# A change to a kernel

A Trainium2 kernel in Tile. Each change is traced through the code before it is run; then its result is given, and at the end why.

## The inputs

From the reference program:

~~~python
D_MODEL = 2048
BATCH = 1
SEQ = 512
DEPTH = 2
HEAD_DIM = 128
RET_HEADS = 6
RET_W = RET_HEADS * HEAD_DIM
RET_CHUNK = 128
DIFF_HEADS = 4
DIFF_QK = HEAD_DIM // 2
DIFF_W = DIFF_HEADS * HEAD_DIM
Q_BLOCK = 128
LRU_W = 768
LRU_BLOCKS = 8
LRU_BW = LRU_W // LRU_BLOCKS
CONV_W = 4
LRU_C = 8.0
D_MIX = RET_W + DIFF_W + LRU_W
SPLIT_SIZES = (RET_W, RET_W, RET_W, RET_W,
               DIFF_W, DIFF_W, DIFF_W, DIFF_W,
               LRU_W, LRU_W)
D_IN = sum(SPLIT_SIZES)
ROPE_THETA = 10000.0
EPS = 1e-6
kernel_name = "hybrid_retention_diffattn_rglru_block"
_drawn_inputs = setup_inputs
def setup_inputs(seed: int = 0) -> dict:
    key = jax.random.key(seed)
    ks = jax.random.split(key, 20)
    f32 = jnp.float32
    x = jax.random.normal(ks[0], (BATCH, SEQ, D_MODEL), f32)
    positions = jnp.broadcast_to(jnp.arange(SEQ, dtype=jnp.int32), (BATCH, SEQ))
    pre_norm_g = 1.0 + 0.05 * jax.random.normal(ks[1], (DEPTH, D_MODEL), f32)
    w_in = jax.random.normal(ks[2], (DEPTH, D_MODEL, D_IN), f32) * (D_MODEL ** -0.5)
    diff_lambda_q1 = 0.1 * jax.random.normal(ks[3], (DEPTH, DIFF_QK), f32)
    diff_lambda_k1 = 0.1 * jax.random.normal(ks[4], (DEPTH, DIFF_QK), f32)
    diff_lambda_q2 = 0.1 * jax.random.normal(ks[5], (DEPTH, DIFF_QK), f32)
    diff_lambda_k2 = 0.1 * jax.random.normal(ks[6], (DEPTH, DIFF_QK), f32)
    diff_subln_g = 1.0 + 0.05 * jax.random.normal(ks[7], (DEPTH, HEAD_DIM), f32)
    lru_conv_w = jax.random.normal(ks[8], (DEPTH, CONV_W, LRU_W), f32) * (CONV_W ** -0.5)
    lru_conv_b = 0.01 * jax.random.normal(ks[9], (DEPTH, LRU_W), f32)
    lru_wa = jax.random.normal(ks[10], (DEPTH, LRU_BLOCKS, LRU_BW, LRU_BW), f32) * (LRU_BW ** -0.5)
    lru_ba = 0.01 * jax.random.normal(ks[11], (DEPTH, LRU_W), f32)
    lru_wx = jax.random.normal(ks[12], (DEPTH, LRU_BLOCKS, LRU_BW, LRU_BW), f32) * (LRU_BW ** -0.5)
    lru_bx = 0.01 * jax.random.normal(ks[13], (DEPTH, LRU_W), f32)
    u = jax.random.uniform(ks[14], (DEPTH, LRU_W), f32, minval=0.9, maxval=0.999)
    s = u ** (1.0 / LRU_C)
    lru_lambda = jnp.log(s) - jnp.log1p(-s)
    w_out = jax.random.normal(ks[15], (DEPTH, D_MIX, D_MODEL), f32) * (D_MIX ** -0.5)
    post_norm_g = 1.0 + 0.05 * jax.random.normal(ks[16], (DEPTH, D_MODEL), f32)
    return {"x": x, "positions": positions, "pre_norm_g": pre_norm_g, "w_in": w_in,
            "diff_lambda_q1": diff_lambda_q1, "diff_lambda_k1": diff_lambda_k1,
            "diff_lambda_q2": diff_lambda_q2, "diff_lambda_k2": diff_lambda_k2,
            "diff_subln_g": diff_subln_g, "lru_conv_w": lru_conv_w, "lru_conv_b": lru_conv_b,
            "lru_wa": lru_wa, "lru_ba": lru_ba, "lru_wx": lru_wx, "lru_bx": lru_bx,
            "lru_lambda": lru_lambda, "w_out": w_out, "post_norm_g": post_norm_g}
def setup_inputs(seed=0):
    import zlib
    import numpy as np
    out = dict(_drawn_inputs(seed))
    spreads = {}
    factors = {'lru_ba': 49.682, 'lru_bx': 29.224}
    for name, (base, spread) in spreads.items():
        noise = np.random.default_rng([zlib.crc32(name.encode()), seed]).standard_normal(out[name].shape)
        drawn = base * np.exp(spread * noise) if base else spread * noise
        out[name] = __import__('jax').numpy.asarray(drawn.astype(out[name].dtype))
    for name, factor in factors.items():
        out[name] = (out[name] * factor).astype(out[name].dtype)
    return out
~~~

## The kernel

This version passes the check below.

~~~python
import math
from collections import deque
from itertools import chain
from contextlib import ExitStack
from fractions import Fraction
import numpy as np
import concourse.bass as bass
import concourse.tile as tile
from concourse import mybir
from concourse._compat import with_exitstack
F32 = mybir.dt.float32
F32R = mybir.dt.float32r
I32 = mybir.dt.int32
BF16 = mybir.dt.bfloat16
AF = mybir.ActivationFunctionType
ALU = mybir.AluOpType
AX = mybir.AxisListType
PSUM = bass.MemoryType.PSUM
DRAM = bass.MemoryType.DRAM
P = 128
DM = 2048
S = 512
DEPTH = 2
NK = DM // P
NT = S // P
D_IN = 6656
D_MIX = 2048
RET_H = 6
DIFF_H = 4
LRU_W = 768
LRU_T = LRU_W // P
BW = 96
EPS = 1e-6
NU = 77
WBUFS = 3
NWARM = 8
HP = 300
XLEAD = {0: 0, 1: 1, 2: 2, 4: 3, 5: 4, 6: 5}
C_RQ, C_RV, C_RG, C_DQ, C_DK, C_DV, C_DG, C_LX = 0, 1536, 2304, 3072, 3584, 4096, 4608, 5120
PP_G, PP_CW, PP_CB, PP_BA, PP_BX, PP_LAM, PP_SUB, PP_SB, PP_N = 0, 16, 40, 46, 52, 58, 64, 65, 69
CP_INV, CP_SGN, CP_KW, CP_KD, CP_G1, CP_G2, CP_N = 0, 1, 2, 8, 14, 20, 26
CM_ID, CM_RET, CM_DIFF, CM_N = 0, 128, 256, 768
_INV_RET = [
    1065353216, 1063071321, 1061099790, 1059396409, 1057924709, 1056341746, 1054144565, 1052246229,
    1050606087, 1049189025, 1047353397, 1045237791, 1043409929, 1041830679, 1040466226, 1038387316,
    1036350251, 1034590252, 1033069632, 1031712886, 1029442674, 1027481237, 1025786578, 1024322413,
    1022704600, 1020518671, 1018630055, 1016998312, 1015588504, 1013719326, 1011614550, 1009796049,
    1008224885, 1006867417, 1004756202, 1002729568, 1000978578, 999465745, 998072996, 995814407,
    993863012, 992177030, 990720361, 989067887, 986893149, 985014201, 983390812, 981988222,
    980085658, 977991660, 976182470, 974619350, 973268833, 971125476, 969109218, 967367195,
    965862107, 964433539, 962186513, 960245111, 958567761, 957118550, 955431585, 953267991,
]
_INV_DIFF = [
    1065353216, 1061157137, 1058010522, 1054337179, 1050798235, 1047712803, 1043732615, 1040747895,
    1036831949, 1033475085, 1030116802, 1026341397, 1023510243, 1019364175, 1016180025, 1012562930,
    1008981770, 1005959600, 1001931932, 998911607, 995049016, 991652109, 988353832, 984533390,
    981668463, 977573004, 974350870, 970790693, 967166816, 964208661, 960132947, 957076594,
]
def _pieces(scale, bits, count):
    rest = Fraction(62831853071795864769252867665590057683943387987502, 10 ** 49) * scale
    unit = Fraction(2) ** int(rest).bit_length()
    out = []
    for _ in range(count):
        unit /= 2 ** bits
        q = rest // unit * unit
        rest -= q
        out.append(float(q))
    return out
class Pass:
    def __init__(self, form, wsrc, kts, banks, act, evac, defer=False):
        self.form, self.wsrc, self.kts = form, wsrc, kts
        self.banks, self.act, self.evac, self.defer = banks, act, evac, defer
@with_exitstack
def tile_hybrid_trunk(ctx, tc, x, xt, pos, ppar, lamqk, w_in, gw, w_out, postg, cp, cm, out):
    nc = tc.nc
    V, A, G, T = nc.vector, nc.scalar, nc.gpsimd, nc.tensor
    ctx.enter_context(tc.manual_schedule(engines={mybir.EngineType.SP}))
    const = ctx.enter_context(tc.tile_pool(name="const", bufs=1))
    up = ctx.enter_context(tc.tile_pool(name="up", bufs=NU))
    wp = ctx.enter_context(tc.tile_pool(name="wp", bufs=WBUFS))
    tp = ctx.enter_context(tc.tile_pool(name="tp", bufs=8))
    pb = ctx.enter_context(tc.tile_pool(name="pb", bufs=4, space=PSUM))
    pm = ctx.enter_context(tc.tile_pool(name="pm", bufs=3, space=PSUM))
    pa = ctx.enter_context(tc.tile_pool(name="pa", bufs=1, space=PSUM))
    dp = ctx.enter_context(tc.tile_pool(name="dp", bufs=1, space=DRAM))
    uid = [0]
    def nm(s):
        uid[0] += 1
        return f"{s}_{uid[0]}"
    def U(s, dt=F32):
        return up.tile([P, S], dt, tag="u", name=nm(s))
    def tiny(s, n):
        t = tp.tile([P, 32], F32, tag="tiny", name=nm(s))
        return t[:, :n]
    def SM(s):
        return pm.tile([P, S], F32, tag="sm", name=nm(s))
    x2 = x.rearrange("b s d -> (b s) d")
    out2 = out.rearrange("b s d -> (b s) d")
    xs = dp.tile([S, DM], F32, name="xs")
    cmt = const.tile([P, CM_N], F32, name="cmt")
    cpt = const.tile([P, CP_N], F32, name="cpt")
    ident = cmt[:, CM_ID:CM_ID + P]
    mret = cmt[:, CM_RET:CM_RET + P]
    pp = []
    for l in range(DEPTH):
        pp.append(const.tile([P, PP_N], F32, name=f"pp{l}"))
    nc.scalar.dma_start(pp[0], ppar[0])
    mhalf = const.tile([P, 8], F32, name="mhalf")
    G.memset(mhalf, -0.5)
    ones = const.tile([P, 1], F32, name="ones")
    G.memset(ones, 1.0)
    A.activation(ones, ones, AF.Identity)
    passes = []
    chunk_list = []
    chunk_tiles = {}
    loaded = [0]
    last_copy = [None]
    def load_chunk(i):
        p, c = chunk_list[i]
        raw = wp.tile([P, 2, S], F32, tag="raw", name=nm("raw"))
        hi = wp.tile([P, 2, S], F32R, tag="whi", name=nm("whi"))
        lo = wp.tile([P, 2, S], F32R, tag="wlo", name=nm("wlo"))
        src = p.wsrc[c].rearrange("p (k c) -> p k c", k=2)
        for a, b in (((0, 1), (1, 2)) if i == 0 else ((0, 2),)):
            if i == 0:
                load_xt(a)
            nc.sync.dma_start(raw[:, a:b, :], src[:, a:b, :])
            last_copy[0] = A.copy(hi[:, a:b, :], raw[:, a:b, :])
            V.tensor_tensor(lo[:, a:b, :], raw[:, a:b, :], hi[:, a:b, :], op=ALU.subtract)
        chunk_tiles[i] = (hi, lo)
    def ensure(i):
        while loaded[0] <= min(i, len(chunk_list) - 1):
            with tc.high_priority(HP):
                load_chunk(loaded[0])
            loaded[0] += 1
    side = deque()
    def pump(n=1):
        for _ in range(n):
            for g in list(side)[:2]:
                try:
                    next(g)
                except StopIteration:
                    side.remove(g)
    def drain():
        while side:
            pump()
    cbase = [0]
    def run_pass(p):
        nb = len(p.banks)
        ps = {b: pb.tile([P, S], F32, tag="big", name=nm("big")) for b in p.banks}
        nch = len(p.kts) // 2
        base = cbase[0]
        cbase[0] += nch
        cnt = {b: 0 for b in p.banks}
        total = len(p.kts) * 3
        def mm(c, b):
            hi, lo = chunk_tiles[base + c]
            for kk in range(2):
                ah, al = p.act[p.kts[2 * c + kk]]
                for wt, at in ((hi, ah), (hi, al), (lo, ah)):
                    if p.form == "A":
                        lhsT, rhs = wt[:, kk, b * P:(b + 1) * P], at
                    else:
                        lhsT, rhs = at[:, b * P:(b + 1) * P], wt[:, kk, :]
                    T.matmul(ps[b], lhsT=lhsT, rhs=rhs, start=(cnt[b] == 0), stop=(cnt[b] == total - 1))
                    cnt[b] += 1
            if cnt[b] == total:
                with tc.high_priority(HP):
                    p.evac(b, ps[b])
        order = []
        rest = 0
        if p.defer:
            order += [(c, b) for c in range(2) for b in p.banks[:2]]
            order += [(c, b) for b in p.banks[2:] for c in range(2)]
            rest = 2
        tail = nch - (2 if nb == 4 else 3)
        for c in range(rest, tail):
            order += [(c, b) for b in p.banks]
        for b in p.banks:
            order += [(c, b) for c in range(tail, nch)]
        for n, (c, b) in enumerate(order):
            ensure(base + max(c, n // nb) + 2)
            mm(c, b)
            if n % 2 == 1:
                pump()
        for c in range(nch):
            del chunk_tiles[base + c]
    cos_r = const.tile([P, S], F32, name="cos_r")
    sin_r = const.tile([P, S], F32, name="sin_r")
    cos_d = const.tile([P, S], F32, name="cos_d")
    sin_d = const.tile([P, S], F32, name="sin_d")
    magic = 12582912.0
    def tables():
        pi_ = U("posi", I32)
        nc.sync.dma_start(pi_, pos.rearrange("b s -> (b s)").partition_broadcast(P))
        nc.sync.dma_start(cpt, cp)
        nc.sync.dma_start(pp[1], ppar[1])
        r = U("ang")
        V.tensor_copy(r, pi_)
        V.tensor_scalar(r, r, cpt[:, CP_INV:CP_INV + 1], None, op0=ALU.mult)
        yield
        tau = 2.0 * math.pi
        def turns(src, unit):
            k = U("turn")
            V.tensor_scalar(k, src, 1.0 / unit, magic, op0=ALU.mult, op1=ALU.add)
            V.tensor_scalar(k, k, -magic, None, op0=ALU.add)
            return k
        def take(k, piece):
            V.scalar_tensor_tensor(r, k, -piece, r, op0=ALU.mult, op1=ALU.add)
        pA = _pieces(32768, 10, 6)
        pB = _pieces(1, 8, 6)
        pC = _pieces(1, 16, 3)
        k1 = turns(r, tau * 32768)
        take(k1, pA[0])
        take(k1, pA[1])
        yield
        k2 = turns(r, tau)
        take(k2, pB[0])
        take(k2, pB[1])
        take(k1, pA[2])
        yield
        k3 = turns(r, tau)
        take(k3, pC[0])
        take(k2, pB[2])
        take(k1, pA[3])
        yield
        k4 = turns(r, tau)
        take(k4, pC[0])
        take(k4, pC[1])
        take(k3, pC[1])
        yield
        for k, q in ((k2, pB[3]), (k1, pA[4]), (k2, pB[4]), (k1, pA[5]), (k2, pB[5]), (k3, pC[2]), (k4, pC[2])):
            take(k, q)
        lim = 3.1415925
        V.tensor_scalar(r, r, lim, -lim, op0=ALU.min, op1=ALU.max)
        yield
        rc = U("rc")
        V.scalar_tensor_tensor(rc, r, -1.0, r, op0=ALU.mult, op1=ALU.max)
        V.tensor_scalar(rc, rc, -1.0, math.pi / 2, op0=ALU.mult, op1=ALU.add)
        yield
        for _ in range(8):
            yield
        sg = cpt[64:128, CP_SGN:CP_SGN + 1]
        with tc.issue_after(last_copy[0].ins):
            A.activation(sin_r[0:64, :], r[0:64, :], AF.Sin)
            A.activation(sin_r[64:128, :], r[0:64, :], AF.Sin, scale=-1.0)
            A.activation(cos_r[0:64, :], rc[0:64, :], AF.Sin)
            A.activation(cos_r[64:128, :], rc[0:64, :], AF.Sin)
            A.activation(sin_d[0:64, :], r[64:128, :], AF.Sin, scale=sg)
            A.activation(sin_d[64:128, :], r[64:128, :], AF.Sin, scale=sg)
            A.activation(cos_d[0:64, :], rc[64:128, :], AF.Sin)
            A.activation(cos_d[64:128, :], rc[64:128, :], AF.Sin)
        yield
    ssx = const.tile([P, NT, 4], F32, name="ssx")
    ssy = const.tile([P, NT, 4], F32, name="ssy")
    rstd = const.tile([P, NT], F32, name="rstd")
    junk = const.tile([P, S], F32, name="junk")
    lamneg = const.tile([P, DEPTH], F32, name="lamneg")
    lruc = const.tile([P, DEPTH, LRU_T], F32, name="lruc")
    subg = const.tile([P, DEPTH], F32, name="subg")
    def rsqrt_mean(dst, src, n, w):
        t = tiny("ms", w)
        V.tensor_scalar(t, src, 1.0 / n, EPS, op0=ALU.mult, op1=ALU.add)
        G.tensor_tensor(dst, t, mhalf[:, :w], op=ALU.pow)
    def layer_params(l):
        lam_init = 0.8 - 0.6 * math.exp(-0.3 * l)
        lq = U("lq")
        nc.sync.dma_start(lq[:, :256], lamqk[l].partition_broadcast(P))
        d = tiny("dots", 2)
        for j in range(2):
            V.tensor_tensor(lq[:, 256 + 64 * j:320 + 64 * j], lq[:, 128 * j:128 * j + 64],
                            lq[:, 128 * j + 64:128 * j + 128], op=ALU.mult)
            V.tensor_reduce(d[:, j:j + 1], lq[:, 256 + 64 * j:320 + 64 * j], op=ALU.add, axis=AX.X)
        yield
        two = tiny("two", 8)
        V.memset(two, 2.0)
        log2e = 1.4426950408889634
        V.tensor_scalar(d, d, log2e, None, op0=ALU.mult)
        e = tiny("e", 2)
        G.tensor_tensor(e, two[:, :2], d, op=ALU.pow)
        yield
        V.tensor_tensor(lamneg[:, l:l + 1], e[:, 1:2], e[:, 0:1], op=ALU.subtract)
        V.tensor_scalar(lamneg[:, l:l + 1], lamneg[:, l:l + 1], -lam_init, None, op0=ALU.add)
        V.tensor_scalar(subg[:, l:l + 1], pp[l][:, PP_SUB:PP_SUB + 1], 1.0 - lam_init, None, op0=ALU.mult)
        lam = pp[l][:, PP_LAM:PP_LAM + LRU_T]
        na = tiny("na", LRU_T)
        V.tensor_scalar(na, lam, -1.0, None, op0=ALU.mult)
        V.tensor_tensor(na, na, lam, op=ALU.min)
        V.tensor_scalar(na, na, log2e, None, op0=ALU.mult)
        u = tiny("u", LRU_T)
        G.tensor_tensor(u, two[:, :LRU_T], na, op=ALU.pow)
        yield
        den = tiny("den", LRU_T)
        V.tensor_scalar(den, u, 2.0, None, op0=ALU.add)
        V.reciprocal(den, den)
        V.tensor_tensor(u, u, den, op=ALU.mult)
        s2 = tiny("s2", LRU_T)
        V.tensor_tensor(s2, u, u, op=ALU.mult)
        acc = tiny("acc", LRU_T)
        V.tensor_scalar(acc, s2, 1.0 / 19, 1.0 / 17, op0=ALU.mult, op1=ALU.add)
        for n in (15, 13, 11, 9, 7, 5, 3, 1):
            V.tensor_tensor(acc, acc, s2, op=ALU.mult)
            V.tensor_scalar(acc, acc, 1.0 / n, None, op0=ALU.add)
        V.tensor_tensor(acc, acc, u, op=ALU.mult)
        mn = tiny("mn", LRU_T)
        V.tensor_scalar(mn, lam, 0.0, None, op0=ALU.min)
        V.scalar_tensor_tensor(acc, acc, -2.0, mn, op0=ALU.mult, op1=ALU.add)
        V.tensor_scalar(lruc[:, l, :], acc, 8.0, None, op0=ALU.mult)
        yield
    def layer_rstd(st):
        ss = tiny("ss", NT)
        V.tensor_reduce(ss, ssx, op=ALU.add, axis=AX.X)
        rsqrt_mean(rstd, ss, DM, NT)
        yield
        ps = SM("rsb")
        for tb in range(NT):
            rb = tp.tile([P, P], F32, tag="rb", name=nm("rb"), bufs=2)
            V.tensor_copy(rb, rstd[:, tb:tb + 1].to_broadcast([P, P]))
            T.transpose(ps[:, tb * P:(tb + 1) * P], rb, ident)
        st["rsb"] = U("rsb")
        V.tensor_copy(st["rsb"], ps)
        yield
    def rope(st, raw, dst, key, kind):
        t2 = U("rt2")
        if kind == "ret":
            V.tensor_tensor(t2[64:128, :], raw[0:64, :], sin_r[0:64, :], op=ALU.mult)
            V.tensor_tensor(t2[0:64, :], raw[64:128, :], sin_r[64:128, :], op=ALU.mult)
            G.tensor_tensor(raw, raw, cos_r, op=ALU.mult)
        else:
            for a, b in ((0, 32), (32, 0), (64, 96), (96, 64)):
                V.tensor_tensor(t2[b:b + 32, :], raw[a:a + 32, :], sin_d[a:a + 32, :], op=ALU.mult)
            G.tensor_tensor(raw, raw, cos_d, op=ALU.mult)
        G.tensor_tensor(raw, raw, t2, op=ALU.add)
        dst[key] = raw
        yield
    def evac_rope(st, ps, dst, key, kind):
        raw = U("qk")
        V.tensor_tensor(raw, ps, st["rsb"], op=ALU.mult)
        side.append(rope(st, raw, dst, key, kind))
    def diff_attention(l, st):
        dq, dk, dv = st["dq"], st["dk"], st["dv"]
        st["dod"] = {}
        units = [(i, h) for i in range(NT) for h in range(DIFF_H)]
        s0s, s1s, wts, accs, pws = {}, {}, {}, {}, {}
        def stage_a(i, h):
            n = (i + 1) * P
            if h == 0:
                s0s[i] = tiny("s0", 4)
                s1s[i] = tiny("s1", 4)
            mx = tiny("mx", 2)
            prob = []
            sc = []
            for c in range(2):
                ps = SM("sc")
                sc.append(ps)
                T.matmul(ps[:, :n], lhsT=dq[h][c * 64:(c + 1) * 64, i * P:(i + 1) * P],
                         rhs=dk[h][c * 64:(c + 1) * 64, :n], start=True, stop=True)
            for c in range(2):
                V.tensor_tensor_reduce(out=sc[c][:, :n], in0=sc[c][:, :n],
                                       in1=cmt[:, CM_DIFF + S - n:CM_DIFF + S], scale=1.0, scalar=-3e38,
                                       op0=ALU.add, op1=ALU.max, accum_out=mx[:, c:c + 1])
            V.tensor_scalar(mx, mx, -0.125, None, op0=ALU.mult)
            for c, sums in ((0, s0s[i]), (1, s1s[i])):
                p = U("pr")
                A.activation(p[:, :n], sc[c][:, :n], AF.Exp, bias=mx[:, c:c + 1], scale=0.125,
                             accum_out=sums[:, h:h + 1])
                prob.append(p)
            cc = tiny("cc", 1)
            V.reciprocal(cc, s1s[i][:, h:h + 1])
            V.scalar_tensor_tensor(cc, cc, lamneg[:, l:l + 1], s0s[i][:, h:h + 1], op0=ALU.mult, op1=ALU.mult)
            V.scalar_tensor_tensor(prob[0][:, :n], prob[1][:, :n], cc, prob[0][:, :n], op0=ALU.mult, op1=ALU.add)
            pws[i, h] = prob[0]
        def stage_b(i, h):
            n = (i + 1) * P
            w = pws.pop((i, h))
            ps = SM("wT")
            for kb in range(i + 1):
                T.transpose(ps[:, kb * P:(kb + 1) * P], w[:, kb * P:(kb + 1) * P], ident)
            wt = U("wT")
            A.copy(wt[:, :n], ps[:, :n])
            wts[i, h] = wt
        def stage_c(i, h):
            if h == 0:
                accs[i] = pa.tile([P, S], F32, tag="acc", name=nm("acc"))
            wt = wts.pop((i, h))
            for kb in range(i + 1):
                T.matmul(accs[i][:, h * P:(h + 1) * P], lhsT=wt[:, kb * P:(kb + 1) * P],
                         rhs=dv[kb][:, h * P:(h + 1) * P], start=(kb == 0), stop=(kb == i))
            if h == DIFF_H - 1:
                o = U("dod")
                V.tensor_copy(o, accs[i])
                sq = U("dsq")
                A.activation(sq, accs[i], AF.Square)
                ss = tiny("dss", 4)
                V.tensor_reduce(ss, sq.rearrange("p (h e) -> p h e", h=DIFF_H), op=ALU.add, axis=AX.X)
                r0 = tiny("r0", 4)
                V.reciprocal(r0, s0s[i])
                V.tensor_tensor(ss, ss, r0, op=ALU.mult)
                V.tensor_tensor(ss, ss, r0, op=ALU.mult)
                f = tiny("df", 4)
                rsqrt_mean(f, ss, P, 4)
                V.tensor_tensor(f, f, r0, op=ALU.mult)
                o3 = o.rearrange("p (h e) -> p h e", h=DIFF_H)
                V.tensor_tensor(o3, o3, f[:, :, None].to_broadcast([P, DIFF_H, P]), op=ALU.mult)
                st["dod"][i] = o
        for n in range(len(units) + 2):
            if n < len(units):
                stage_a(*units[n])
            if 0 <= n - 1 < len(units):
                stage_b(*units[n - 1])
            if 0 <= n - 2 < len(units):
                stage_c(*units[n - 2])
            yield
            if units[min(n, 15)][0] >= 2:
                yield
    def evac_dv(st):
        def f(tb, ps):
            t = U("dv")
            A.activation(t, ps, AF.Identity, scale=rstd[:, tb:tb + 1])
            st["dv"][tb] = t
        return f
    def silu_gate(ps, tb, width, name):
        s = U(name)
        A.activation(s[:, :width], ps, AF.Sigmoid, scale=rstd[:, tb:tb + 1])
        return s
    def evac_dg(st):
        def f(tb, ps):
            s = silu_gate(ps, tb, S, "dgs")
            V.scalar_tensor_tensor(s, ps, rstd[:, tb:tb + 1], s, op0=ALU.mult, op1=ALU.mult)
            st["dg"][tb] = s
        return f
    def diff_final(l, st):
        for tb in range(NT):
            V.tensor_tensor(st["dod"][tb], st["dod"][tb], st["dg"][tb], op=ALU.mult)
        yield
        for h in range(DIFF_H):
            ps = SM("dT")
            for tb in range(NT):
                T.transpose(ps[:, tb * P:(tb + 1) * P], st["dod"][tb][:, h * P:(h + 1) * P], ident)
            hi, lo = U("mhi", F32R), U("mlo", F32R)
            A.activation(hi, ps, AF.Identity, scale=subg[:, l:l + 1])
            V.scalar_tensor_tensor(lo, ps, subg[:, l:l + 1], hi, op0=ALU.mult, op1=ALU.subtract)
            st["mix"][6 + h] = (hi, lo)
            yield
    def lru_half(l, st, hf):
        pr = pp[l]
        wts = []
        for g in range(2):
            raw, hi, lo = U("gwr"), U("gwh", F32R), U("gwl", F32R)
            nw = 4 * BW
            nc.sync.dma_start(raw[:BW, :nw], gw[l, hf, g])
            A.copy(hi[:BW, :nw], raw[:BW, :nw])
            V.tensor_tensor(lo[:BW, :nw], raw[:BW, :nw], hi[:BW, :nw], op=ALU.subtract)
            wts.append((hi, lo))
        yield
        xc, xh, xl = [], [], []
        x4h, x4l = U("x4h", F32R), U("x4l", F32R)
        for j in range(3):
            t = 3 * hf + j
            lx = st["lx"][t]
            cw = [pr[:, PP_CW + 4 * t + q:PP_CW + 4 * t + q + 1] for q in range(4)]
            c = U("xc")
            V.tensor_scalar(c, lx, cw[3], pr[:, PP_CB + t:PP_CB + t + 1], op0=ALU.mult, op1=ALU.add)
            for q in (2, 1, 0):
                d = 3 - q
                V.scalar_tensor_tensor(c[:, d:], lx[:, :S - d], cw[q], c[:, d:], op0=ALU.mult, op1=ALU.add)
            h = U("xh", F32R)
            A.copy(h, c)
            A.copy(x4h[32 * j:32 * j + 32, :], c[BW:P, :])
            lo = U("xl", F32R)
            V.tensor_tensor(lo[:BW, :], c[:BW, :], h[:BW, :], op=ALU.subtract)
            V.tensor_tensor(x4l[32 * j:32 * j + 32, :], c[BW:P, :], h[BW:P, :], op=ALU.subtract)
            xc.append(c), xh.append(h), xl.append(lo)
            yield
        xh.append(x4h), xl.append(x4l)
        gates = [[U("gt") for _ in range(3)] for _ in range(2)]
        for g in range(2):
            wh, wl = wts[g]
            for b in range(4):
                ps = SM("gate")
                cols = slice(b * BW, (b + 1) * BW)
                for n, (wt, at) in enumerate(((wh, xh[b]), (wh, xl[b]), (wl, xh[b]))):
                    T.matmul(ps[:BW, :], lhsT=wt[:BW, cols], rhs=at[:BW, :], start=(n == 0), stop=(n == 2))
                if b < 3:
                    bcol = (PP_BA, PP_BX)[g] + 3 * hf + b
                    A.activation(gates[g][b][:BW, :], ps[:BW, :], AF.Sigmoid, bias=pr[:BW, bcol:bcol + 1])
                else:
                    bcol = PP_SB + 2 * g + hf
                    for j in range(3):
                        A.activation(gates[g][j][BW:P, :], ps[32 * j:32 * j + 32, :], AF.Sigmoid,
                                     bias=pr[32 * j:32 * j + 32, bcol:bcol + 1])
                yield
        for j in range(3):
            G.tensor_tensor(gates[1][j], gates[1][j], xc[j], op=ALU.mult)
        nms, as_ = [], []
        for j in range(3):
            t = 3 * hf + j
            c = lruc[:, l, t:t + 1]
            a = U("la")
            A.activation(a, gates[0][j], AF.Exp, scale=c)
            th = U("lt")
            A.activation(th, gates[0][j], AF.Tanh, scale=c)
            a2 = gates[0][j]
            G.tensor_tensor(a2, a, a, op=ALU.mult)
            V.scalar_tensor_tensor(a2, a2, 1.0, th, op0=ALU.add, op1=ALU.mult)
            nms.append(a2), as_.append(a)
            yield
        for j in range(3):
            t = 3 * hf + j
            A.activation(nms[j], nms[j], AF.Sqrt, scale=-1.0)
            V.tensor_tensor(nms[j], nms[j], gates[1][j], op=ALU.mult)
            h = U("lh")
            V.tensor_tensor_scan(h, as_[j], nms[j], 0.0, op0=ALU.mult, op1=ALU.add)
            st["lh"][t] = h
            yield
    def evac_lx(st, ps, t):
        o = U("lx")
        V.tensor_tensor(o, ps, st["rsb"], op=ALU.mult)
        st["lx"][t] = o
    def evac_lg(st, ps, t):
        o = U("lg")
        V.tensor_tensor(o, ps, st["rsb"], op=ALU.mult)
        s = U("lgs")
        A.activation(s, o, AF.Sigmoid)
        G.tensor_tensor(s, s, o, op=ALU.mult)
        st["lg"][t] = s
    def lru_final(st):
        for t in range(LRU_T):
            m = st["lh"][t]
            V.tensor_tensor(m, m, st["lg"][t], op=ALU.mult)
            hi, lo = U("mhi", F32R), U("mlo", F32R)
            A.copy(hi, m)
            V.tensor_tensor(lo, m, hi, op=ALU.subtract)
            st["mix"][10 + t] = (hi, lo)
            yield
    def ret_head(l, st, h):
        q, k, v = st["rq"][h], st["rk"][h], st["rv"][h]
        ps = SM("rs")
        for n in range(NT):
            T.matmul(ps[:, n * P:(n + 1) * P], lhsT=k[:, n * P:(n + 1) * P], rhs=q[:, n * P:(n + 1) * P],
                     start=True, stop=True)
        pk = SM("rk")
        for n in range(NT - 1):
            T.transpose(pk[:, n * P:(n + 1) * P], k[:, n * P:(n + 1) * P], ident)
        sT = U("sT")
        V.scalar_tensor_tensor(sT.rearrange("p (n i) -> p n i", n=NT), ps.rearrange("p (n i) -> p n i", n=NT),
                               cpt[:, CP_KW + h:CP_KW + h + 1], mret[:, None, :].to_broadcast([P, NT, P]),
                               op0=ALU.mult, op1=ALU.mult)
        kn = U("kn")
        A.activation(kn[:, :384], pk[:, :384], AF.Identity, scale=cpt[:, CP_KD + h:CP_KD + h + 1])
        yield
        pv = SM("kv")
        for n in range(NT - 1):
            T.matmul(pv[:, n * P:(n + 1) * P], lhsT=kn[:, n * P:(n + 1) * P], rhs=v[:, n * P:(n + 1) * P],
                     start=True, stop=True)
        dec = math.exp(P * math.log1p(-(2.0 ** (-5 - h))))
        sst = U("rst")
        V.tensor_copy(sst[:, :P], pv[:, :P])
        for n in (1, 2):
            V.scalar_tensor_tensor(sst[:, n * P:(n + 1) * P], sst[:, (n - 1) * P:n * P], dec,
                                   pv[:, n * P:(n + 1) * P], op0=ALU.mult, op1=ALU.add)
        yield
        po = SM("ro")
        for n in range(NT):
            T.matmul(po[:, n * P:(n + 1) * P], lhsT=sT[:, n * P:(n + 1) * P], rhs=v[:, n * P:(n + 1) * P],
                     start=True, stop=(n == 0))
            if n:
                T.matmul(po[:, n * P:(n + 1) * P], lhsT=q[:, n * P:(n + 1) * P],
                         rhs=sst[:, (n - 1) * P:n * P], start=False, stop=True)
        sq = U("rsq")
        A.activation(sq, po, AF.Square)
        ss = tiny("rss", 4)
        V.tensor_reduce(ss, sq.rearrange("p (n e) -> p n e", n=NT), op=ALU.add, axis=AX.X)
        V.tensor_scalar(ss, ss, cpt[:, CP_G2 + h:CP_G2 + h + 1], EPS, op0=ALU.mult, op1=ALU.add)
        f = tiny("rf", 4)
        G.tensor_tensor(f, ss, mhalf[:, :4], op=ALU.pow)
        V.tensor_scalar(f, f, cpt[:, CP_G1 + h:CP_G1 + h + 1], None, op0=ALU.mult)
        o = U("ro")
        V.tensor_tensor(o.rearrange("p (n e) -> p n e", n=NT), po.rearrange("p (n e) -> p n e", n=NT),
                        f[:, :, None].to_broadcast([P, NT, P]), op=ALU.mult)
        st["ro"][h] = o
        del st["rq"][h], st["rk"][h], st["rv"][h]
        yield
    def ret_all(l, st, heads):
        for h in heads:
            yield from ret_head(l, st, h)
    def ret_final(st, heads):
        for h in heads:
            o = st["ro"].pop(h)
            G.tensor_tensor(o, o, st["rg"][h], op=ALU.mult)
            ps = SM("rT")
            for tb in range(NT):
                T.transpose(ps[:, tb * P:(tb + 1) * P], o[:, tb * P:(tb + 1) * P], ident)
            hi, lo = U("mhi", F32R), U("mlo", F32R)
            A.copy(hi, ps)
            V.tensor_tensor(lo, ps, hi, op=ALU.subtract)
            st["mix"][h] = (hi, lo)
            yield
    def evac_rvg(st, items):
        def f(tb, ps):
            gl = [j for j, (kind, h) in enumerate(items) if kind == "g"]
            if gl:
                g0, g1 = gl[0] * P, (gl[-1] + 1) * P
                s = silu_gate(ps[:, g0:g1], tb, g1 - g0, "rgs")
            for j, (kind, h) in enumerate(items):
                d = st["rv" if kind == "v" else "rg"]
                if h not in d:
                    d[h] = U("r" + kind)
                dst = d[h][:, tb * P:(tb + 1) * P]
                src = ps[:, j * P:(j + 1) * P]
                if kind == "v":
                    if j % 2:
                        A.activation(dst, src, AF.Identity, scale=rstd[:, tb:tb + 1])
                    else:
                        V.tensor_scalar(dst, src, rstd[:, tb:tb + 1], None, op0=ALU.mult)
                else:
                    V.scalar_tensor_tensor(dst, src, rstd[:, tb:tb + 1], s[:, j * P - g0:(j + 1) * P - g0],
                                           op0=ALU.mult, op1=ALU.mult)
        return f
    def load_x(l, st):
        src = x2 if l == 0 else xs
        for tb in range(NT):
            for n in range(4):
                t = U("xr")
                nc.sync.dma_start(t, src[tb * P:(tb + 1) * P, n * S:(n + 1) * S])
                st["xr"][tb, n] = t
                if n % 2:
                    yield
    def evac_y(l, st, n):
        def f(tb, ps):
            y = U("y")
            A.activation(junk, ps, AF.Square, accum_out=ssy[:, tb, n:n + 1])
            st["y"][tb, n] = y
            if n == 3:
                ss = tiny("sy", 1)
                V.tensor_reduce(ss, ssy[:, tb, :], op=ALU.add, axis=AX.X)
                st["ry"][tb] = tiny("ry", 1)
                rsqrt_mean(st["ry"][tb], ss, DM, 1)
            V.tensor_tensor(y, ps, st["pg"][n], op=ALU.mult)
            if n == 3 and l == DEPTH - 1:
                for q in range(4):
                    finish(l, st, tb, q)
            elif n == 3:
                if tb % 2:
                    for q in range(4):
                        for t in (tb - 1, tb):
                            finish(l, st, t, q)
                    if l < DEPTH - 1:
                        for q in range(4):
                            for t in (tb - 1, tb):
                                A.activation(junk, st["y"][t, q], AF.Square, accum_out=ssx[:, t, q:q + 1])
        return f
    def finish(l, st, tb, n):
        last = l == DEPTH - 1
        rs, y, xr = st["ry"][tb], st["y"][tb, n], st["xr"].pop((tb, n))
        if last and n == 3:
            A.activation(y, y, AF.Identity, scale=rs)
            G.tensor_tensor(y, y, xr, op=ALU.add)
        else:
            V.scalar_tensor_tensor(y, y, rs, xr, op0=ALU.mult, op1=ALU.add)
        dst = out2 if last else xs
        eng = nc.sync if last and tb >= 2 else nc.gpsimd
        eng.dma_start(dst[tb * P:(tb + 1) * P, n * S:(n + 1) * S], y)
        if not last:
            hn = st["next"]["h"]
            ps = SM("hT")
            for j in range(4):
                T.transpose(ps[:, j * P:(j + 1) * P], y[:, j * P:(j + 1) * P], ident)
            for j in range(4):
                k = 4 * n + j
                if k not in hn:
                    hn[k] = (U("hhi", F32R), U("hlo", F32R))
                hi, lo = (t[:, tb * P:(tb + 1) * P] for t in hn[k])
                g = pp[l + 1][:, PP_G + k:PP_G + k + 1]
                A.activation(hi, ps[:, j * P:(j + 1) * P], AF.Identity, scale=g)
                V.scalar_tensor_tensor(lo, ps[:, j * P:(j + 1) * P], g, hi, op0=ALU.mult, op1=ALU.subtract)
    def new_state():
        return {k: {} for k in ("h", "dq", "dk", "dv", "dg", "lx", "lg", "lh", "rq", "rk", "rv", "rg", "ro",
                                "mix", "y", "ry", "xr", "pg")}
    states = [new_state() for _ in range(DEPTH)]
    for l in range(DEPTH - 1):
        states[l]["next"] = states[l + 1]
    allk = list(range(NK))
    outk = list(range(10, 16)) + list(range(0, 10))
    layer_passes = []
    for l in range(DEPTH):
        st = states[l]
        W = w_in[l]
        tbs = list(range(NT))
        def A_(c0, evac):
            return Pass("A", W[c0 // S], allk, tbs, st["h"], evac)
        def B_(c0, evac, defer=False):
            return Pass("B", W[c0 // S], allk, tbs, st["h"], evac, defer)
        def ev_rq(st, base):
            def f(b, ps):
                i = base + b
                evac_rope(st, ps, st["rq"] if i < 6 else st["rk"], i % 6, "ret")
            return f
        def ev_l(st, base):
            def f(b, ps):
                i = base + b
                if i < 6:
                    evac_lx(st, ps, i)
                else:
                    evac_lg(st, ps, i - 6)
            return f
        seq = [
            (B_(C_DV, evac_dv(st), l > 0), []),
            (A_(C_DQ, lambda b, ps, st=st: evac_rope(st, ps, st["dq"], b, "diff")), []),
            (A_(C_DK, lambda b, ps, st=st: evac_rope(st, ps, st["dk"], b, "diff")),
             [lambda st=st, l=l: diff_attention(l, st)]),
            (A_(C_LX, ev_l(st, 0)), [lambda st=st, l=l: lru_half(l, st, 0)]),
            (A_(C_LX + 512, ev_l(st, 4)), [lambda st=st, l=l: lru_half(l, st, 1)]),
            (A_(C_LX + 1024, ev_l(st, 8)), [lambda st=st: lru_final(st)]),
            (A_(C_RQ, ev_rq(st, 0)), []),
            (A_(C_RQ + 512, ev_rq(st, 4)), []),
            (A_(C_RQ + 1024, ev_rq(st, 8)), []),
            (B_(C_RV, evac_rvg(st, [("v", 0), ("v", 1), ("v", 2), ("v", 3)])),
             [lambda st=st, l=l: ret_all(l, st, range(4))]),
            (B_(C_RV + 512, evac_rvg(st, [("v", 4), ("v", 5), ("g", 0), ("g", 1)])),
             [lambda st=st, l=l: ret_all(l, st, (4, 5))]),
            (B_(C_RV + 1024, evac_rvg(st, [("g", 2), ("g", 3), ("g", 4), ("g", 5)])),
             [lambda st=st: ret_final(st, range(6))]),
            (B_(C_DG, evac_dg(st)), [lambda st=st, l=l: diff_final(l, st)]),
        ]
        WO = w_out[l]
        for n in range(4):
            groups = [tbs] if n < 3 else [[0, 1], [2, 3]]
            for g in groups:
                seq.append((Pass("B", WO[n], outk, g, st["mix"], evac_y(l, st, n)), []))
        layer_passes.append(seq)
        for p, _ in seq:
            passes.append(p)
            for c in range(len(p.kts) // 2):
                chunk_list.append((p, c))
    st = states[0]
    xts = {}
    def load_xt(k):
        xts[k] = U("xT")
        nc.sync.dma_start(xts[k], xt[k * P:(k + 1) * P, :])
    def start_h(k):
        hi, lo = U("hhi", F32R), U("hlo", F32R)
        g = pp[0][:, PP_G + k:PP_G + k + 1]
        A.activation(hi, xts[k], AF.Identity, scale=g)
        V.scalar_tensor_tensor(lo, xts[k], g, hi, op0=ALU.mult, op1=ALU.subtract)
        st["h"][k] = (hi, lo)
    def start_norm():
        nc.sync.dma_start(cmt, cm)
        acc = [U("xsq"), U("xsq")]
        for k in range(NK):
            sq = acc[(0,1)[k==3]] if k in (0,3) else U("xs2")
            A.activation(sq, xts[k], AF.Square)
            if k not in (0,3):
                (V, G)[int(k % 4 == 3)].tensor_tensor(acc[int(k % 4 == 3)], acc[int(k % 4 == 3)], sq, op=ALU.add)
            if k % 2:
                yield
        ps = SM("ssx")
        for tb in range(NT):
            for j in range(2):
                T.matmul(ps[:, tb:tb + 1], lhsT=acc[j][:, tb * P:(tb + 1) * P], rhs=ones,
                         start=(j == 0), stop=(j == 1))
        V.tensor_copy(ssx[:, :, 0], ps[:, :NT])
        V.memset(ssx[:, :, 1:], 0.0)
        yield from layer_rstd(st)
    warm = const.tile([P, S], BF16, name="warm")
    G.memset(warm, 0.0)
    wps = SM("warm")
    for n in range(NWARM):
        T.matmul(wps, lhsT=warm[:, :P], rhs=warm, start=(n == 0), stop=(n == NWARM - 1))
    V.tensor_copy(junk[:, :1], wps[:, :1])
    for k in range(NK):
        if k % 2 == 0 and k // 2 in XLEAD:
            ensure(XLEAD[k // 2])
        if k > 1:
            load_xt(k)
        start_h(k)
    for l in range(DEPTH):
        st = states[l]
        if l == 0:
            side.append(chain(start_norm(), tables(), layer_params(0), layer_params(1)))
        else:
            side.append(layer_rstd(st))
        for i, (p, tasks) in enumerate(layer_passes[l]):
            if i == 13:
                drain()
            if i in (13, 14, 15, 16):
                n = i - 13
                st["pg"][n] = U("pg")
                nc.sync.dma_start(st["pg"][n], postg[l, n * S:(n + 1) * S].partition_broadcast(P))
            if i == 15:
                side.append(load_x(l, st))
            run_pass(p)
            for t in tasks:
                side.append(t())
def _constants():
    f32 = np.float32
    idx = np.arange(P, dtype=np.float64)
    lg = np.log1p(-np.power(2.0, -5.0 - np.arange(RET_H)))
    cp = np.zeros((P, CP_N), f32)
    cp[:64, CP_INV] = np.array(_INV_RET, np.uint32).view(f32)
    cp[64:96, CP_INV] = np.array(_INV_DIFF, np.uint32).view(f32)
    cp[96:128, CP_INV] = np.array(_INV_DIFF, np.uint32).view(f32)
    cp[:, CP_SGN] = np.where(np.arange(P) >= 96, -1.0, 1.0)
    sc = P ** -0.5
    cp[:, CP_KW:CP_KW + 6] = np.exp(-(idx[:, None] + 1.0) * lg[None, :]) * sc
    cp[:, CP_KD:CP_KD + 6] = np.exp((P - 1.0 - idx[:, None]) * lg[None, :]) * sc
    cp[:, CP_G1:CP_G1 + 6] = np.exp((idx[:, None] + 1.0) * lg[None, :])
    cp[:, CP_G2:CP_G2 + 6] = np.exp(2.0 * (idx[:, None] + 1.0) * lg[None, :]) / P
    cm = np.zeros((P, CM_N), f32)
    cm[:, CM_ID:CM_ID + P] = np.eye(P)
    i = np.arange(P)
    cm[:, CM_RET:CM_RET + P] = (i[None, :] >= i[:, None])
    cm[:, CM_DIFF + 384:CM_DIFF + 512] = np.where(i[None, :] <= i[:, None], 0.0, -1e30)
    return cp, cm
def _lru_order():
    order = []
    for hf in range(2):
        for j in range(3):
            order += range((4 * hf + j) * BW, (4 * hf + j + 1) * BW)
            order += range((4 * hf + 3) * BW + 32 * j, (4 * hf + 3) * BW + 32 * j + 32)
    return np.array(order)
def _param_block(inp, lru):
    f32 = np.float32
    pp = np.zeros((DEPTH, P, PP_N), f32)
    pp[:, :, PP_G:PP_G + NK] = np.asarray(inp["pre_norm_g"]).reshape(DEPTH, NK, P).transpose(0, 2, 1)
    cw = np.asarray(inp["lru_conv_w"])[:, :, lru].reshape(DEPTH, 4, LRU_T, P)
    pp[:, :, PP_CW:PP_CW + 24] = cw.transpose(0, 3, 2, 1).reshape(DEPTH, P, 24)
    for col, name in ((PP_CB, "lru_conv_b"), (PP_BA, "lru_ba"), (PP_BX, "lru_bx"), (PP_LAM, "lru_lambda")):
        v = np.asarray(inp[name])[:, lru]
        pp[:, :, col:col + LRU_T] = v.reshape(DEPTH, LRU_T, P).transpose(0, 2, 1)
    pp[:, :, PP_SUB] = np.asarray(inp["diff_subln_g"])
    for g, name in enumerate(("lru_ba", "lru_bx")):
        for hf in range(2):
            pp[:, :BW, PP_SB + 2 * g + hf] = np.asarray(inp[name])[:, (4 * hf + 3) * BW:(4 * hf + 4) * BW]
    return pp
def _gate_blocks(inp):
    w = np.stack([np.asarray(inp["lru_wa"]), np.asarray(inp["lru_wx"])], axis=1)
    w = w.reshape(DEPTH, 2, 2, 4, BW, BW)
    return w.transpose(0, 2, 1, 4, 3, 5).reshape(DEPTH, 2, 2, BW, 4 * BW)
def _chunks(w):
    d, r, c = w.shape
    w = w.reshape(d, r // (2 * P), 2, P, c // S, S)
    return w.transpose(0, 4, 1, 3, 2, 5).reshape(d, c // S, r // (2 * P), P, 2 * S)
def kernel(**inputs):
    import concourse.bacc as _bacc
    from concourse.bass_utils import run_bass_kernel_spmd as _run
    cp, cm = _constants()
    lru = _lru_order()
    x = np.asarray(inputs["x"])
    w_in, w_out = np.asarray(inputs["w_in"]), np.asarray(inputs["w_out"])
    cols = np.concatenate([np.arange(C_LX), C_LX + lru, C_LX + LRU_W + lru])
    rows = np.concatenate([D_MIX - LRU_W + lru, np.arange(D_MIX - LRU_W)])
    lam = np.concatenate([np.asarray(inputs[f"diff_lambda_{n}"]) for n in ("q1", "k1", "q2", "k2")], axis=1)
    arrays = {
        "in_x": x,
        "in_xt": x[0].T,
        "in_pos": np.asarray(inputs["positions"]),
        "in_ppar": _param_block(inputs, lru),
        "in_lamqk": lam,
        "in_w_in": _chunks(w_in[:, :, cols]),
        "in_gw": _gate_blocks(inputs),
        "in_w_out": _chunks(w_out[:, rows, :]),
        "in_postg": np.asarray(inputs["post_norm_g"]),
        "in_cp": cp,
        "in_cm": cm,
    }
    arrays = {k: np.ascontiguousarray(v) for k, v in arrays.items()}
    nc = _bacc.Bacc("TRN2", target_bir_lowering=False, num_devices=1)
    args = [nc.dram_tensor(k, v.shape, mybir.dt.from_np(v.dtype), kind="ExternalInput").ap()
            for k, v in arrays.items()]
    args.append(nc.dram_tensor("out_0", (1, S, DM), F32, kind="ExternalOutput").ap())
    with tile.TileContext(nc) as tc:
        tile_hybrid_trunk(tc, *args)
    r = _run(nc, [arrays], core_ids=[0])
    return r.results[0]["out_0"]
~~~

## The check

Each version is built for the chip and then run in the instruction-level simulator with its race detector on. The run must end, and the outputs must be finite and agree with the reference within bounds. A version can fail by a data race, a semaphore race, a deadlock, NaN or inf, wrong values, a read of memory that it has not written, or a refusal by the build. The simulator fills memory that was never written with NaN and refuses most reads of bytes that still belong to an earlier tile. Tile gives a tile its slot at its first write; tiles of one tag take their slots in the order in which the code first writes them, while other ready work may be reordered; a deadlock over slots is found when the kernel is built.

## Change 1, to the kernel above

~~~diff
--- before.py
+++ after.py
@@ -751,7 +751,7 @@
             sq = acc[(0,1)[k==3]] if k in (0,3) else U("xs2")
             A.activation(sq, xts[k], AF.Square)
             if k not in (0,3):
-                (V, G)[int(k % 4 == 3)].tensor_tensor(acc[int(k % 4 == 3)], acc[int(k % 4 == 3)], sq, op=ALU.add)
+                (V, G)[int(k % 3 == 2)].tensor_tensor(acc[int(k % 3 == 2)], acc[int(k % 3 == 2)], sq, op=ALU.add)
             if k % 2:
                 yield
         ps = SM("ssx")
~~~

### Trace

1. The diff has one hunk, in `start_norm`. The engine and accumulator selector changes from `int(k % 4 == 3)` to `int(k % 3 == 2)`, in all three places. It touches `acc[0]` and `acc[1]` (tag "u", [128, 512] fp32), the temporaries `xs2` (same tag), and the choice between V and G. The lines `sq = acc[(0,1)[k==3]] if k in (0,3) else U("xs2")` and `if k not in (0,3):` are unchanged. No PSUM bank, pool size or shape changes.

2. Who writes the accumulators first? `acc = [U("xsq"), U("xsq")]` only makes the two tiles. At k=0, `sq = acc[0]`, and `A.activation(sq, xts[k], AF.Square)` writes the whole of `acc[0]`. At k=3, `(0,1)[k==3]` is 1, so the Square writes the whole of `acc[1]`. These are the two seeding writes; no memset stands beside them.

3. The old selector by hand:
   - Index 1 is taken at k = 3, 7, 11, 15, and k=3 is the seed itself. The first add into `acc[1]` is k=7, after the seed.
   - Index 0 is taken at k = 1, 2, 4, 5 and so on, all after the seed at k=0.

   The constant 3 in the seeding line therefore belongs to `k % 4 == 3`.

4. The new selector by hand:
   - k=0: seed of `acc[0]`.
   - k=1: 1 % 3 is 1, index 0, V adds into `acc[0]`, which is seeded.
   - k=2: 2 % 3 is 2, index 1, so `G.tensor_tensor(acc[1], acc[1], sq, op=ALU.add)` is issued.
   - k=3: Square overwrites `acc[1]`.
   - k=5, 8, 11, 14: G adds into `acc[1]`.
   - k=4, 6, 7, 9, 10, 12, 13, 15: V adds into `acc[0]`.

5. Is anything in `acc[1]` at k=2? The instruction names it both as in0 and as output. The only earlier lines of the generator are the `cmt` load, the write of `acc[0]` and the k=0, 1 and 2 squares. None names `acc[1]`. The seed at k=3 comes later in program order, and dependency tracking places it behind the k=2 access to the same tile, so it cannot rescue the read. The suspicion stands: all 512 columns on 128 partitions are read with no writer.

6. Which bytes would those be? The slot of `acc[1]` is taken at its first write, now the k=2 add. Before the side generator starts, the startup code creates 16 `xT`, 16 `hhi` and 16 `hlo`, 48 tiles. Then come `acc[0]` and the `xs2` tiles of k=1 and k=2, 51 in all, below `NU = 77`. If the slot is fresh, the bytes are the NaN fill. If the allocator hands back an earlier tile's slot, they are that tile's bytes. Either is an illegitimate read.

7. What would follow if the read were tolerated? At k=3 the Square overwrites all of `acc[1]`, so a NaN from k=2 would not reach `ps`. The square of k=2 would be lost. The mean would then cover 15 of the 16 row blocks, against `rsqrt_mean(rstd, ss, DM, NT)` dividing by 2048. rstd would be about 3% high in layer 0. That is a second, later fault, with wrong but finite values.

8. Engine legality: GpSimd reads and writes SBUF only here, and `acc`, `sq` are SBUF tiles, fp32, full partitions. The add is legal. V takes eight adds after k=3 and G four, each on one tile.

9. Is there a race between the two accumulators? V touches only `acc[0]` and G only `acc[1]`. The k=3 Square on A after the G add on `acc[1]` is a write after access on one tile, which Tile orders with a semaphore. The matmuls `lhsT=acc[j][:, tb * P:(tb + 1) * P]` come after all 16 trips. No race appears.

10. Slots: the number of `U` calls is unchanged at 14 `xs2` and 2 `xsq`. Only the first write of `acc[1]` moves one trip earlier, still after the k=2 `xs2` and before the k=4 one. With 52 tiles at that point, no shortage arises, so no cycle is formed.

11. Ranking: the k=2 read of `acc[1]` before any write is certain on every schedule, and is met before the values of `rstd` can matter. The lost square of k=2 is also certain but shows only at the output comparison. The forecast is a failure by a read of never-written memory at the GpSimd add of k=2.

Verdict before the run: it reads memory that it has not written, or goes out of bounds (chance of passing: 2 in 100).

### Result

The version read memory that it had not written, or went out of bounds.

~~~text
RuntimeError: Attempt to read data for sbuf tensor xsq_73_267 (id: 91) accessed memory that's uninitialized
~~~

## Trying a fix

Step 5 of the trace already found this fault: the tensor xsq_73_267 in the message is one of the two "xsq" tiles, and the one read before any write is acc[1], at the k=2 add on G. The repair must move the seed of acc[1] from k=3 to k=2, in both seeding lines.

~~~diff
--- before.py
+++ after.py
@@ -749,7 +749,7 @@
         acc = [U("xsq"), U("xsq")]
         for k in range(NK):
-            sq = acc[(0,1)[k==3]] if k in (0,3) else U("xs2")
+            sq = acc[(0,1)[k==2]] if k in (0,2) else U("xs2")
             A.activation(sq, xts[k], AF.Square)
-            if k not in (0,3):
+            if k not in (0,2):
                 (V, G)[int(k % 3 == 2)].tensor_tensor(acc[int(k % 3 == 2)], acc[int(k % 3 == 2)], sq, op=ALU.add)
             if k % 2:
~~~

With the seed at k=2, the Square writes all of acc[1], and G adds only at k=5, 8, 11 and 14. V adds k=1, 3, 4, 6, 7, 9, 10, 12, 13 and 15 into acc[0], so all 16 squares are counted once. The tile count stays at 14 xs2 and 2 xsq. The new risk is the changed rounding order of the sum and a slightly shifted slot order, both small. Chance of passing: 96 in 100.

The patched version passed the check.

The run confirms that moving the seed of `acc[1]` to k=2 removes the unwritten read; it was not run on a chip. The patch cures the fault and keeps the new selector: GpSimd keeps its adds at k=5, 8, 11 and 14, and only its k=2 add gives way to the seed. The try's "must move the seed" is too strong: a memset of `acc[1]` before k=2, with the k=3 square added instead of overwriting, would also do.

## Why change 1 failed

The rule, that an accumulator is written before it is read, comes from the code and the message. Before the change `k % 4 == 3` first selected index 1 at k=3, the seed itself, so the first add into `acc[1]` was at k=7. A chip would be harmed too (not run): the k=3 Square overwrites the k=2 add, so the mean covers 15 of 16 blocks and `rstd` in layer 0 is high by sqrt(16/15).

The trace in hindsight. Step 5 decided it, with step 4's trips. The recount agrees: 48 startup tiles, 51 before the add, 14 `xs2` tiles, eight V adds and four G adds after k=3. Step 5's list of the earlier lines leaves out the k=1 V add, which names `acc[0]` and not `acc[1]`, so its conclusion holds. Step 6 left open whether the slot was fresh or reused; 51 against 77 shows only that no slot had to be reused, and either way the message reports a read of `acc[1]` before it was written. The second fault, step 7's lost k=2 square, is absent from the patched version, where that square is itself the seed of `acc[1]` and the k=3 square is added into `acc[0]`. No run shows its effect alone, since the simulator stopped at the read.

To carry over. When a change alters which accumulator a loop trip adds to, and the accumulators are seeded by particular trips instead of a memset, list for each accumulator the first trip that adds and the trip that seeds it. Check also that no seed overwrites an earlier add.
